# Weight loads staged in a second SBUF region for most stages, with the attention buffers re-placed to make room

A Trainium2 kernel in raw Bass, reviewed for correctness before it was run.

## The reference

~~~python
import math
import jax, jax.numpy as jnp
from jax import lax
import numpy as np
D_MODEL = 1024
BATCH = 1
SEQ = 512
DEPTH = 2
MIX_WIDTH = D_MODEL
HEAD_DIM = 64
N_HEADS_DIFF = MIX_WIDTH // (4 * HEAD_DIM)
N_HEADS_FOX = MIX_WIDTH // (2 * HEAD_DIM)
DIFF_WIDTH = N_HEADS_DIFF * 2 * HEAD_DIM
FOX_WIDTH = N_HEADS_FOX * HEAD_DIM
IN_WIDTH = 3 * DIFF_WIDTH + 3 * FOX_WIDTH + N_HEADS_FOX
ROT_DIM = HEAD_DIM // 4
ROPE_THETA = 500000.0
Q_BLOCK = 128
D_FF = ((8 * D_MODEL // 3 + 255) // 256) * 256
EPS = 1e-6
NEG_INF = -1e30
def rms_norm(x, g):
    xf = x.astype(jnp.float32)
    y = xf * lax.rsqrt(jnp.mean(xf * xf, axis=-1, keepdims=True) + EPS)
    return (y * g.astype(jnp.float32)).astype(x.dtype)
def rotary_tables(positions, dtype):
    inv_freq = 1.0 / (ROPE_THETA ** (jnp.arange(0, ROT_DIM, 2, dtype=jnp.float32) / ROT_DIM))
    ang = positions.astype(jnp.float32)[..., None] * inv_freq
    cos = jnp.cos(ang)[:, :, None, :].astype(dtype)
    sin = jnp.sin(ang)[:, :, None, :].astype(dtype)
    return cos, sin
def partial_rotary(t, cos, sin):
    half = ROT_DIM // 2
    t1, t2, rest = t[..., :half], t[..., half:ROT_DIM], t[..., ROT_DIM:]
    return jnp.concatenate([t1 * cos - t2 * sin, t2 * cos + t1 * sin, rest], axis=-1)
def diff_attention(q, k, v, lam):
    b, s = q.shape[0], q.shape[1]
    nb = s // Q_BLOCK
    scale = HEAD_DIM ** -0.5
    q_blocks = q.reshape(b, nb, Q_BLOCK, N_HEADS_DIFF, 2, HEAD_DIM).swapaxes(0, 1)
    k_pos = jnp.arange(s)
    def block(args):
        i, qi = args
        q_pos = i * Q_BLOCK + jnp.arange(Q_BLOCK)
        causal = q_pos[:, None] >= k_pos[None, :]
        logits = jnp.einsum('bqhmd,bkhmd->bhmqk', qi, k).astype(jnp.float32) * scale
        logits = jnp.where(causal, logits, NEG_INF)
        p = jax.nn.softmax(logits, axis=-1)
        p = p[:, :, 0] - lam * p[:, :, 1]
        return jnp.einsum('bhqk,bkhe->bqhe', p.astype(v.dtype), v)
    o = lax.map(block, (jnp.arange(nb), q_blocks))
    return o.swapaxes(0, 1).reshape(b, s, N_HEADS_DIFF, 2 * HEAD_DIM)
def forgetting_attention(q, k, v, log_f):
    b, s = q.shape[0], q.shape[1]
    nb = s // Q_BLOCK
    scale = HEAD_DIM ** -0.5
    c = jnp.cumsum(log_f, axis=1)
    c_k = c.transpose(0, 2, 1)[:, :, None, :]
    q_blocks = q.reshape(b, nb, Q_BLOCK, N_HEADS_FOX, HEAD_DIM).swapaxes(0, 1)
    c_blocks = c.reshape(b, nb, Q_BLOCK, N_HEADS_FOX).swapaxes(0, 1)
    k_pos = jnp.arange(s)
    def block(args):
        i, qi, ci = args
        q_pos = i * Q_BLOCK + jnp.arange(Q_BLOCK)
        causal = q_pos[:, None] >= k_pos[None, :]
        decay = ci.transpose(0, 2, 1)[..., None] - c_k
        logits = jnp.einsum('bqhd,bkhd->bhqk', qi, k).astype(jnp.float32) * scale + decay
        logits = jnp.where(causal, logits, NEG_INF)
        p = jax.nn.softmax(logits, axis=-1)
        return jnp.einsum('bhqk,bkhd->bqhd', p.astype(v.dtype), v)
    o = lax.map(block, (jnp.arange(nb), q_blocks, c_blocks))
    return o.swapaxes(0, 1).reshape(b, s, N_HEADS_FOX, HEAD_DIM)
def first_inputs(seed: int = 0) -> dict:
    key = jax.random.key(seed)
    ks = jax.random.split(key, 16)
    f32 = jnp.float32
    def nrm(k, shape, scale):
        return jax.random.normal(k, shape, f32) * scale
    def gain(k, n):
        return 1.0 + 0.05 * jax.random.normal(k, (DEPTH, n), f32)
    return {
        "x": nrm(ks[0], (BATCH, SEQ, D_MODEL), 1.0),
        "positions": jnp.broadcast_to(jnp.arange(SEQ, dtype=jnp.int32), (BATCH, SEQ)),
        "attn_pre_g": gain(ks[1], D_MODEL),
        "w_in": nrm(ks[2], (DEPTH, D_MODEL, IN_WIDTH), D_MODEL ** -0.5),
        "forget_bias": jax.random.uniform(ks[3], (DEPTH, N_HEADS_FOX), f32, 1.0, 6.0),
        "lam_q1": nrm(ks[4], (DEPTH, HEAD_DIM), 0.1),
        "lam_k1": nrm(ks[5], (DEPTH, HEAD_DIM), 0.1),
        "lam_q2": nrm(ks[6], (DEPTH, HEAD_DIM), 0.1),
        "lam_k2": nrm(ks[7], (DEPTH, HEAD_DIM), 0.1),
        "diff_sub_g": gain(ks[8], 2 * HEAD_DIM),
        "w_out": nrm(ks[9], (DEPTH, MIX_WIDTH, D_MODEL), MIX_WIDTH ** -0.5),
        "attn_post_g": gain(ks[10], D_MODEL),
        "ffn_pre_g": gain(ks[11], D_MODEL),
        "w_gate": nrm(ks[12], (DEPTH, D_MODEL, D_FF), D_MODEL ** -0.5),
        "w_up": nrm(ks[13], (DEPTH, D_MODEL, D_FF), D_MODEL ** -0.5),
        "w_down": nrm(ks[14], (DEPTH, D_FF, D_MODEL), D_FF ** -0.5),
        "ffn_post_g": gain(ks[15], D_MODEL),
    }
def first_block(x, positions, attn_pre_g, w_in, forget_bias, lam_q1, lam_k1, lam_q2, lam_k2,
              diff_sub_g, w_out, attn_post_g, ffn_pre_g, w_gate, w_up, w_down, ffn_post_g):
    b, s, _ = x.shape
    f32 = jnp.float32
    cos, sin = rotary_tables(positions, x.dtype)
    split_at = [DIFF_WIDTH, 2 * DIFF_WIDTH, 3 * DIFF_WIDTH,
                3 * DIFF_WIDTH + FOX_WIDTH, 3 * DIFF_WIDTH + 2 * FOX_WIDTH,
                3 * DIFF_WIDTH + 3 * FOX_WIDTH]
    for l in range(DEPTH):
        h = rms_norm(x, attn_pre_g[l])
        proj = h @ w_in[l]
        qa, ka, va, qb, kb, vb, f_logit = jnp.split(proj, split_at, axis=-1)
        qa = partial_rotary(qa.reshape(b, s, 2 * N_HEADS_DIFF, HEAD_DIM), cos, sin)
        ka = partial_rotary(ka.reshape(b, s, 2 * N_HEADS_DIFF, HEAD_DIM), cos, sin)
        qa = qa.reshape(b, s, N_HEADS_DIFF, 2, HEAD_DIM)
        ka = ka.reshape(b, s, N_HEADS_DIFF, 2, HEAD_DIM)
        va = va.reshape(b, s, N_HEADS_DIFF, 2 * HEAD_DIM)
        lam_init = 0.8 - 0.6 * math.exp(-0.3 * l)
        lam = (jnp.exp(jnp.sum(lam_q1[l].astype(f32) * lam_k1[l].astype(f32)))
               - jnp.exp(jnp.sum(lam_q2[l].astype(f32) * lam_k2[l].astype(f32)))
               + lam_init)
        oa = diff_attention(qa, ka, va, lam)
        oa = rms_norm(oa, diff_sub_g[l]) * (1.0 - lam_init)
        log_f = jax.nn.log_sigmoid(f_logit.astype(f32) + forget_bias[l].astype(f32))
        ob = forgetting_attention(qb.reshape(b, s, N_HEADS_FOX, HEAD_DIM),
                                  kb.reshape(b, s, N_HEADS_FOX, HEAD_DIM),
                                  vb.reshape(b, s, N_HEADS_FOX, HEAD_DIM), log_f)
        mixed = jnp.concatenate([oa.reshape(b, s, DIFF_WIDTH), ob.reshape(b, s, FOX_WIDTH)], axis=-1)
        x = x + rms_norm(mixed @ w_out[l], attn_post_g[l])
        h = rms_norm(x, ffn_pre_g[l])
        y = (jax.nn.silu(h @ w_gate[l]) * (h @ w_up[l])) @ w_down[l]
        x = x + rms_norm(y, ffn_post_g[l])
    return x
DEPTH_2 = 1
SB_HEADS = 8
SB_HEAD_DIM = 64
SB_WIDTH = SB_HEADS * SB_HEAD_DIM
HG_HEADS = 4
HG_KEY_DIM = 128
HG_VAL_DIM = 128
HG_KEY_WIDTH = HG_HEADS * HG_KEY_DIM
HG_WIDTH = HG_HEADS * HG_VAL_DIM
HG_CHUNK = 64
MIX_WIDTH_2 = SB_WIDTH + HG_WIDTH
FFN_HIDDEN = -(-8 * D_MODEL // (3 * 256)) * 256
IN_SIZES = (SB_WIDTH, SB_WIDTH, SB_WIDTH, HG_KEY_WIDTH, HG_KEY_WIDTH,
            HG_WIDTH, HG_WIDTH, D_MODEL, D_MODEL)
IN_WIDTH_2 = sum(IN_SIZES)
def rms_norm_2(x, g):
    xf = x.astype(jnp.float32)
    y = xf * lax.rsqrt(jnp.mean(xf * xf, axis=-1, keepdims=True) + EPS)
    return (y * g.astype(jnp.float32)).astype(x.dtype)
def split_cols(t, sizes):
    idx, acc = [], 0
    for s in sizes[:-1]:
        acc += s
        idx.append(acc)
    return jnp.split(t, idx, axis=-1)
def stick_breaking_attention(q, k, v):
    seq = q.shape[2]
    scale = SB_HEAD_DIM ** -0.5
    outs = []
    for blk in range(seq // Q_BLOCK):
        t0 = blk * Q_BLOCK
        end = t0 + Q_BLOCK
        qb, kb, vb = q[:, :, t0:end], k[:, :, :end], v[:, :, :end]
        z = jnp.einsum('bhtd,bhsd->bhts', qb, kb).astype(jnp.float32) * scale
        t_idx = t0 + jnp.arange(Q_BLOCK)[:, None]
        s_idx = jnp.arange(end)[None, :]
        causal = s_idx < t_idx
        sp = jnp.where(causal, jax.nn.softplus(z), 0.0)
        rest = lax.cumsum(sp, axis=3, reverse=True) - sp
        w = jnp.where(causal, jnp.exp(jax.nn.log_sigmoid(z) - rest), 0.0)
        outs.append(jnp.einsum('bhts,bhsd->bhtd', w.astype(vb.dtype), vb))
    return jnp.concatenate(outs, axis=2)
def hgrn2_mixer(q_in, f_in, i_in, g_in, lb, norm_g):
    B, S, _ = q_in.shape
    n_chunks = S // HG_CHUNK
    f = lb + (1.0 - lb) * jax.nn.sigmoid(f_in.astype(jnp.float32))
    log_f = jnp.log(f)
    key = 1.0 - f
    q = jax.nn.silu(q_in.astype(jnp.float32))
    val = i_in.astype(jnp.float32)
    def to_chunks(t):
        return t.reshape(B, n_chunks, HG_CHUNK, HG_HEADS, -1).transpose(1, 0, 3, 2, 4)
    mask = jnp.tril(jnp.ones((HG_CHUNK, HG_CHUNK), dtype=bool))[:, :, None]
    def step(state, xs):
        qc, kc, vc, gc = xs
        b = jnp.cumsum(gc, axis=2)
        diff = b[:, :, :, None, :] - b[:, :, None, :, :]
        decay = jnp.exp(jnp.where(mask, diff, -jnp.inf))
        attn = jnp.einsum('bhtk,bhsk,bhtsk->bhts', qc, kc, decay)
        o_intra = jnp.einsum('bhts,bhsv->bhtv', attn, vc)
        o_inter = jnp.einsum('bhtk,bhkv->bhtv', qc * jnp.exp(b), state)
        b_last = b[:, :, -1:, :]
        new_state = jnp.exp(b_last[:, :, 0, :])[..., None] * state + \
            jnp.einsum('bhsk,bhsv->bhkv', kc * jnp.exp(b_last - b), vc)
        return new_state, o_intra + o_inter
    s0 = jnp.zeros((B, HG_HEADS, HG_KEY_DIM, HG_VAL_DIM), jnp.float32)
    _, o = lax.scan(step, s0, (to_chunks(q), to_chunks(key), to_chunks(val), to_chunks(log_f)))
    o = o.transpose(1, 0, 3, 2, 4).reshape(B, S, HG_HEADS, HG_VAL_DIM)
    o = rms_norm_2(o, norm_g)
    gate = jax.nn.silu(g_in.astype(jnp.float32)).reshape(B, S, HG_HEADS, HG_VAL_DIM)
    return (o * gate).reshape(B, S, HG_WIDTH).astype(q_in.dtype)
def hybrid_layer(x, norm1_g, w_in, q_norm_g, k_norm_g, lb, hg_norm_g, w_branch, w_out,
                 norm2_g, w_gate, w_up, w_down):
    B, S, _ = x.shape
    xn = rms_norm_2(x, norm1_g)
    proj = xn @ w_in
    q_sb, k_sb, v_sb, q_hg, f_hg, i_hg, g_hg, gate_sb, gate_hg = split_cols(proj, IN_SIZES)
    def heads(t):
        return t.reshape(B, S, SB_HEADS, SB_HEAD_DIM).transpose(0, 2, 1, 3)
    q = rms_norm_2(heads(q_sb), q_norm_g)
    k = rms_norm_2(heads(k_sb), k_norm_g)
    o_sb = stick_breaking_attention(q, k, heads(v_sb))
    o_sb = o_sb.transpose(0, 2, 1, 3).reshape(B, S, SB_WIDTH)
    o_hg = hgrn2_mixer(q_hg, f_hg, i_hg, g_hg, lb, hg_norm_g)
    y_sb = o_sb @ w_branch[:SB_WIDTH]
    y_hg = o_hg @ w_branch[SB_WIDTH:]
    mixed = jax.nn.sigmoid(gate_sb) * y_sb + jax.nn.sigmoid(gate_hg) * y_hg
    h = x + mixed @ w_out
    hn = rms_norm_2(h, norm2_g)
    ffn = (jax.nn.silu(hn @ w_gate) * (hn @ w_up)) @ w_down
    return h + ffn
def second_inputs(seed: int = 0) -> dict:
    key = jax.random.key(seed)
    ks = jax.random.split(key, 13)
    n = jax.random.normal
    f32 = jnp.float32
    return {
        "x": n(ks[0], (BATCH, SEQ, D_MODEL), f32),
        "norm1_g": 1.0 + 0.02 * n(ks[1], (DEPTH_2, D_MODEL), f32),
        "w_in": n(ks[2], (DEPTH_2, D_MODEL, IN_WIDTH_2), f32) * D_MODEL ** -0.5,
        "q_norm_g": 1.0 + 0.02 * n(ks[3], (DEPTH_2, SB_HEAD_DIM), f32),
        "k_norm_g": 1.0 + 0.02 * n(ks[4], (DEPTH_2, SB_HEAD_DIM), f32),
        "lb_table": 0.5 * n(ks[5], (DEPTH_2 + 1, HG_KEY_WIDTH), f32),
        "hg_norm_g": 1.0 + 0.02 * n(ks[6], (DEPTH_2, HG_VAL_DIM), f32),
        "w_branch": n(ks[7], (DEPTH_2, MIX_WIDTH_2, D_MODEL), f32) * SB_WIDTH ** -0.5,
        "w_out": n(ks[8], (DEPTH_2, D_MODEL, D_MODEL), f32) * D_MODEL ** -0.5,
        "norm2_g": 1.0 + 0.02 * n(ks[9], (DEPTH_2, D_MODEL), f32),
        "w_ffn_gate": n(ks[10], (DEPTH_2, D_MODEL, FFN_HIDDEN), f32) * D_MODEL ** -0.5,
        "w_ffn_up": n(ks[11], (DEPTH_2, D_MODEL, FFN_HIDDEN), f32) * D_MODEL ** -0.5,
        "w_ffn_down": n(ks[12], (DEPTH_2, FFN_HIDDEN, D_MODEL), f32) * FFN_HIDDEN ** -0.5,
    }
def second_block(x, norm1_g, w_in, q_norm_g, k_norm_g, lb_table, hg_norm_g, w_branch, w_out,
              norm2_g, w_ffn_gate, w_ffn_up, w_ffn_down):
    lower_bounds = jnp.cumsum(jax.nn.softmax(lb_table.astype(jnp.float32), axis=0), axis=0)
    h = x
    for layer in range(DEPTH_2):
        h = hybrid_layer(h, norm1_g[layer], w_in[layer], q_norm_g[layer], k_norm_g[layer],
                         lower_bounds[layer], hg_norm_g[layer], w_branch[layer], w_out[layer],
                         norm2_g[layer], w_ffn_gate[layer], w_ffn_up[layer], w_ffn_down[layer])
    return h
def setup_inputs(seed=0):
    out = dict(first_inputs(seed))
    for name, value in second_inputs(seed + 1).items():
        if name != "x":
            out[name + "_2"] = value
    return out
def reference(
    x, positions, attn_pre_g, w_in, forget_bias, lam_q1, lam_k1, lam_q2, lam_k2, diff_sub_g,
    w_out, attn_post_g, ffn_pre_g, w_gate, w_up, w_down, ffn_post_g, norm1_g_2, w_in_2,
    q_norm_g_2, k_norm_g_2, lb_table_2, hg_norm_g_2, w_branch_2, w_out_2, norm2_g_2,
    w_ffn_gate_2, w_ffn_up_2, w_ffn_down_2,
):
    x = first_block(
        x, positions, attn_pre_g, w_in, forget_bias, lam_q1, lam_k1, lam_q2, lam_k2, diff_sub_g,
        w_out, attn_post_g, ffn_pre_g, w_gate, w_up, w_down, ffn_post_g,
    )
    return second_block(
        x, norm1_g_2, w_in_2, q_norm_g_2, k_norm_g_2, lb_table_2, hg_norm_g_2, w_branch_2,
        w_out_2, norm2_g_2, w_ffn_gate_2, w_ffn_up_2, w_ffn_down_2,
    )
_drawn_inputs = setup_inputs
def setup_inputs(seed=0):
    import zlib
    import numpy as np
    out = dict(_drawn_inputs(seed))
    spreads = {}
    factors = {'norm1_g_2': 8.0,
     'q_norm_g_2': 26.425,
     'k_norm_g_2': 27.515,
     'lb_table_2': 8.0,
     'hg_norm_g_2': 8.0,
     'norm2_g_2': 7.617}
    for name, (base, spread) in spreads.items():
        noise = np.random.default_rng([zlib.crc32(name.encode()), seed]).standard_normal(out[name].shape)
        drawn = base * np.exp(spread * noise) if base else spread * noise
        out[name] = __import__('jax').numpy.asarray(drawn.astype(out[name].dtype))
    for name, factor in factors.items():
        out[name] = (out[name] * factor).astype(out[name].dtype)
    return out
~~~

## The kernel before

This version passed the check below.

Parts that the change does not touch are left out, as marked.

~~~python
import math
from contextlib import ExitStack
import numpy as np
import concourse.bass as bass
from concourse import mybir
F32 = mybir.dt.float32
F32R = mybir.dt.float32r
BF16 = mybir.dt.bfloat16
I32 = mybir.dt.int32
ALU = mybir.AluOpType
ACT = mybir.ActivationFunctionType
AX = mybir.AxisListType
P = 128
SEQ = 512
D = 1024
DEPTH = 2
T = SEQ // P
KD = D // P
CW = 512
F = 2816
KF = F // P
HD = 64
NEG = -1.0e30
EPS = 1e-6
ROT = 8
THETA = 500000.0
LAM_INIT = [0.8 - 0.6 * math.exp(-0.3 * l) for l in range(DEPTH)]
R = 4
JOIN, TURN, PRODUCT, OUTPUT = 2, 5, 6, 7
PROBS = TURN + 1
LEVELS = 7
EXP_TABLE = "natural_log_exp_and_others"
TWO_PI = []
# ... lines 34 to 41 left out
ROUND = 1.5 * 2 ** 23
# ... lines 43 to 61 left out
UPTO = 0
AFTER = LEVELS + 1
BEFORE = LEVELS + 2
ONES = LEVELS + 3
STAGES = []
# ... lines 67 to 74 left out
LAPS = dict(STAGES)
FFN_SEEN = {"ffn0": 0, "ffn1": 11, "ffn2": 22}
SETS = {"in": (3, 3), "out": (1, 1), "ffn": (0, 0), "down": (1, 1), "in2": (1, 1), "branch": (2, 2), "out2": (1, 0)}
# ... lines 78 to 83 left out
WOVEN = range(2, 11)
SB_UNITS, HG_UNITS = 32, 16
SB_AFTER, HG_AFTER = 4, 3
SIDE = [[] for _ in range(4 * len(WOVEN))]
# ... lines 88 to 94 left out
STEPS_OF = {"turn": 1, "sb": 3, "gates": 4, "hg": 7}
DOWN_SUBS = [2] * 7 + [1, 1] + [2] * 3
assert sum(DOWN_SUBS) == KF
def build(nc, x, positions, attn_pre_g, w_in, forget_bias, lam_q1, lam_k1, lam_q2, lam_k2, diff_sub_g,
# ... lines 99 to 102 left out
    with ctx:
        def sb(name, shape, dt=F32, scope=ctx):
            return scope.enter_context(nc.sbuf_tensor(name, shape, dt))
        def sem(name):
            return ctx.enter_context(nc.semaphore(name))
        X = sb("X", [P, T, D])
# ... lines 109 to 114 left out
        SUMS = sums_r[:, :, :].bitcast(F32)
        PAIRS = sb("PAIRS", [P, LEVELS + 1, P], BF16)
# ... lines 117 to 120 left out
        GR = sb("GR", [P, D], F32R, gr)
        gr.close()
        G = sb("G", [P, D])
# ... lines 124 to 147 left out
        ht_hi = sb("ht_hi", [P, KF, SEQ], F32R, r2)
        ht_lo = sb("ht_lo", [P, KF, SEQ], F32R, r2)
        silu_g = sb("silu_g", [P, 2, SEQ], F32, r2)
        h_tmp = sb("h_tmp", [P, SEQ], F32, r2)
        r2.close()
        r2r = ExitStack()
        R2R = sb("R2R", [P, 28672], F32R, r2r)
        r2r.close()
        R2 = sb("R2", [P, 28672])
        def at1(a, *dims):
            return view(R1, a, dims)
        def at2(a, *dims):
            return view(R2, a, dims)
        def at2r(a, *dims):
            return view(R2R, a, dims)
        def view(tensor, a, dims):
            n = int(np.prod(dims))
            ap = tensor[:, a:a + n]
            if len(dims) == 2:
                return ap.rearrange("p (a b) -> p a b", b=dims[1])
            if len(dims) == 3:
                return ap.rearrange("p (a b c) -> p a b c", b=dims[1], c=dims[2])
            return ap
        XN = at2(0, T, D)
        QA = at2(0, T, CW)
        KA = at2(2048, T, CW)
        MIX = XN
        VA = at2(4096, T, CW)
        QB = at2(6160, T, 8, 66)
        KB = at2(8272, T, 8, 66)
        VB = at2(10384, T, 8, 65)
        QAT = (at2(12464, 4, SEQ), at2(23216, 4, SEQ))
        KAT = at2(14512, 4, SEQ)
        prob = at2(16560, PROBS, SEQ)
        probT = at2(20144, 2, SEQ)
        f_rows = at2(21168, 1, SEQ)[0:16, 0, :]
        SQ = at2(21168, T, CW)
        rot = at2(16560, 4, T, ROT * 8)
        QBT = at1(0, 8, SEQ)
        KBT = at1(4096, 8, SEQ)
        YG_out = at2(4096, T, D)
        YG_down = at1(0, T, D)
        junk_down = at1(4096, T, CW)
        QST = (at2(4096, 4, SEQ), at2(24064, 4, SEQ))
        KST = at2(6144, 4, SEQ)
        VS = at2(8192, T, CW)
        QS, KS = at2(10240, T, CW), at2(12288, T, CW)
        SQ2 = at2(15872, T, CW)
        sb_l = [at2(10240 + 512 * n, 1, SEQ)[:, 0, :] for n in range(6)]
        sp_hi, sp_lo = at2r(13312, 2, 1280), at2r(26112, 2, 1280)
        sp_f = view(G, 0, (2, SEQ))
        QHT, KHT = at2(15872, 4, SEQ), at2(17920, 4, SEQ)
        VAL, GG = at2(19968, T, CW), at2(22016, T, CW)
        GATE_SB = at2(24064, T, D)
        NE = LEVELS + 2
        LOGF = at2r(4096, T, CW)
        logf_lo = (view(GR, 0, (T, P)), view(GR, T * P, (T, P)), at2r(12672, T, P), at2r(28160, T, P))
        q_sig, logf_t, g_sig = at2(6144, 4, SEQ), at2(8448, 4, SEQ), at2(10496, T, CW)
# ... lines 206 to 212 left out
        GATE_HG = (at2(13824, T, CW), at2(6144, T, CW))
# ... lines 214 to 223 left out
        PS = ctx.enter_context(nc.psum_tensor("PS", [P, 8, 512], F32))
# ... lines 225 to 245 left out
        lb_max, lb_exp = sem("lb_max"), sem("lb_exp")
        sig_done, qk_copied, qk_sq, log_done, f_sum = (sem(n) for n in ("sig_done", "qk_copied", "qk_sq", "log_done", "f_sum"))
        z_mm, l_done, sp_done, rest_mm, arg_done, w_exp, w_mask, av_mm, av_ev = (
            sem(n) for n in ("z_mm", "l_done", "sp_done", "rest_mm", "arg_done", "w_exp", "w_mask", "av_mm", "av_ev"))
        e_mm, e_exp, after_mm, after_exp, qe_done, ke_done, a_mm, a_sum, ket_mm, ket_ev, kv_mm, state_done, oh_mm, oh_ev = (
            sem(n) for n in ("e_mm", "e_exp", "after_mm", "after_exp", "qe_done", "ke_done", "a_mm", "a_sum", "ket_mm",
                             "ket_ev", "kv_mm", "state_done", "oh_mm", "oh_ev"))
        in2_tile, in2_ev, lf_mm, lf_act, lf_dve, gate_sig = (
            sem(n) for n in ("in2_tile", "in2_ev", "lf_mm", "lf_act", "lf_dve", "gate_sig"))
        a_read, joined, diff_sq, diff_rstd = sem("a_read"), sem("joined"), sem("diff_sq"), sem("diff_rstd")
        y_sb_done, final_ready = sem("y_sb_done"), sem("final_ready")
        const_total = []
        TS_OF = {"in0": 0, "out0": 1, "ffn0": 2, "in1": 3, "out1": 4, "ffn1": 5, "in2": 6, "branch2": 7, "out2": 8, "ffn2": 9}
        weights = {}
        for l in range(DEPTH):
            weights[f"in{l}"] = w_in[l]
            weights[f"out{l}"] = w_out[l]
            weights[f"ffn{l}"] = (w_gate[l], w_up[l])
            weights[f"down{l}"] = w_down[l]
        weights["in2"] = w_in_2[0]
        weights["branch2"] = w_branch_2[0]
        weights["out2"] = w_out_2[0]
        weights["ffn2"] = (w_ffn_gate_2[0], w_ffn_up_2[0])
        weights["down2"] = w_ffn_down_2[0]
        def is_down(stage):
            return stage.startswith("down")
        def first_set(stage):
            return 1 if is_down(stage) else 0
        def is_ffn(stage):
            return stage.startswith("ffn")
        TAIL = 1
        TILED = ["out0", "down0", "out1", "down1", "out2", "down2"]
        def wait_tile(engine, stage, t):
            if t < T - 1:
                engine.wait_ge(tile_done, (T - 1) * TILED.index(stage) + t + 1)
            else:
                engine.wait_ge(w_used, 4 * (LAP0[stage] + LAPS[stage]))
        DIFF_SUMS, DIFF_ROOT = 43, 49
        def lap_subs(stage, lap3):
            return DOWN_SUBS[4 * lap3:4 * lap3 + 4] if is_down(stage) else [2] * 4
        items1 = []
        for h in range(4):
            cols = slice(h * P, (h + 1) * P)
            items1 += [(QA[:, :, cols], P, [q[:, h, :] for q in QAT], one_head[:, 0, :]), (KA[:, :, cols], P, KAT[:, h, :], 1.0)]
        for h in range(8):
            items1 += [(QB[:, :, h, :], 66, QBT[0:66, h, :], HD ** -0.5), (KB[:, :, h, :], 66, KBT[0:66, h, :], 1.0)]
        items2 = []
        for h in range(4):
            cols = slice(h * P, (h + 1) * P)
# ... lines 295 to 305 left out
        hg_units = [(i, h) for i in range(T) for h in range(4)]
        psum_e = PS[:, 4:6, :].rearrange("p b (l t) -> p (b l) t", t=P)
        psum_a = PS[:, 6, :].rearrange("p (l t) -> p l t", t=P)
        dtot = small[:, 4, 28:32]
        n_states = 4 * (T - 1)
        def states_before(u):
            return min(u, n_states)
        def in2_slot(j):
            return (LAP0["in2"] + WOVEN[0] + j // 4, j % 4) if j < 4 * len(WOVEN) else (LAP0["branch2"], j - 4 * len(WOVEN))
        def wait_in2(engine, c, t):
            if t < T - 1:
                engine.wait_ge(in2_tile, (T - 1) * (c - WOVEN[0]) + t + 1)
            else:
                engine.wait_ge(w_used, 4 * (LAP0["in2"] + c) + 4)
        block = ctx.enter_context(nc.Block())
        @block.sync
        def _(sp):
            for t in range(T):
                sp.dma_start(X[:, t, :], x[0, t * P:(t + 1) * P, :]).then_inc(x_in[t], 16)
            def load_lap(stage, lap, chunk, lap3):
                row = P * sum(sum(lap_subs(stage, before)) for before in range(lap3))
                for r, subs in enumerate(lap_subs(stage, lap3)):
                    rows = slice(row, row + subs * P)
                    row += subs * P
                    if lap is not None:
                        sp.wait_ge(w_used, 4 * (lap - 1) + r + 1)
                    if is_ffn(stage):
                        gate, up = weights[stage]
                        half = CW // 2
                        sp.dma_start(raw[:, r, :, 0:half],
                                     gate[rows, bass.ds(chunk * half, half)].rearrange("(k p) n -> p k n", p=P)
                                     ).then_inc(raw_in[r], 16)
                        sp.dma_start(raw[:, r, :, half:CW],
                                     up[rows, bass.ds(chunk * half, half)].rearrange("(k p) n -> p k n", p=P)
                                     ).then_inc(up_in[r], 16)
                    else:
                        sp.dma_start(raw[:, r, 0:subs, :],
                                     weights[stage][rows, bass.ds(chunk * CW, CW)].rearrange("(k p) n -> p k n", p=P)
                                     ).then_inc(raw_in[r], 16)
            load_lap("in0", None, 0, 0)
            loads = [
                (sums_f, sums), (causal_f, causal), (pairs_f, pairs),
                (pos_i, positions[0].rearrange("(t p) -> p t", p=P)), (freq, inv_freq.partition_broadcast(P)),
                (gcol[:, 3, :], attn_pre_g[1].rearrange("(k p) -> p k", p=P)),
                (gcol[:, 6, :], norm1_g_2[0].rearrange("(k p) -> p k", p=P)),
                (gcol[:, 9, :], norm2_g_2[0].rearrange("(k p) -> p k", p=P)),
                (gcol[:, 7, 4:5], hg_norm_g_2[0].unsqueeze(1)),
                (lbc[:, 0:2, :], lb_table_2.rearrange("l (h p) -> p l h", p=P)),
            ]
            for l in range(DEPTH):
                loads += [
                    (fw_raw[:, l], w_in[l][:, 3072:3080].rearrange("(k p) n -> p k n", p=P)),
                    (fbias[:, l, :], forget_bias[l].partition_broadcast(P)),
                    (gcol[:, 3 * l + 2, :], ffn_pre_g[l].rearrange("(k p) -> p k", p=P)),
                    (gcol[:, 3 * l + 1, 0:1], diff_sub_g[l].unsqueeze(1)),
                ]
                for n, v in enumerate((lam_q1, lam_k1, lam_q2, lam_k2)):
                    loads.append((lam_in[:, 4 * l + n, :], v[l].partition_broadcast(P)))
            for n in range(2):
                loads.append((qkg[64 * n:64 * n + 64, 0:1], q_norm_g_2[0].unsqueeze(1)))
                loads.append((qkg[64 * n:64 * n + 64, 1:2], k_norm_g_2[0].unsqueeze(1)))
            for dst, src in loads:
                sp.dma_start(dst, src, allow_slow_non_contiguous=True).then_inc(const_in, 16)
            const_total.append(16 * len(loads))
            sp.dma_start(G[:, :], attn_post_g[0].partition_broadcast(P)).then_inc(gain_in, 16)
            for stage, laps in STAGES:
                first = 1 if stage == "in0" else 0
                if is_down(stage):
                    with sp.Fori(0, 2) as chunk:
                        for lap3 in range(3):
                            load_lap(stage, LAP0[stage] + chunk * 3 + lap3, chunk, lap3)
                else:
                    with sp.Fori(first, laps) as chunk:
                        load_lap(stage, LAP0[stage] + chunk, chunk, 0)
            sp.wait_ge(final_ready, 1)
            sp.dma_start(out[0, :, 0:CW].rearrange("(t p) n -> p t n", p=P), X[:, :, 0:CW]).then_inc(out_done, 16)
            for t in range(T):
                sp.wait_ge(final_ready, t + 2)
                sp.dma_start(out[0, t * P:(t + 1) * P, CW:D], X[:, t, CW:D]).then_inc(out_done, 16)
            sp.wait_ge(out_done, 16 * (T + 1))
        @block.gpsimd
        def _(pool):
            def lo_slot(lap, r):
                pool.wait_ge(hi_ready, 4 * lap + r + 1)
                nc.gpsimd.tensor_tensor(w_lo[:, r], raw[:, r], w_hi[:, r].bitcast(F32), ALU.subtract).then_inc(lo_ready, 1)
            def lo_lap(stage, lap, lap3):
                for r, subs in enumerate(lap_subs(stage, lap3)):
                    pool.wait_ge(hi_ready, 4 * lap + r + 1)
                    nc.gpsimd.tensor_tensor(w_lo[:, r, 0:subs, :], raw[:, r, 0:subs, :],
                                            w_hi[:, r, 0:subs, :].bitcast(F32), ALU.subtract).then_inc(lo_ready, 1)
            for stage, laps in STAGES:
                if is_down(stage):
                    with pool.Fori(0, 2) as chunk:
                        for lap3 in range(3):
                            lo_lap(stage, LAP0[stage] + chunk * 3 + lap3, lap3)
                elif stage in ("out0", "out1"):
                    l = int(stage[-1])
                    lo_lap(stage, LAP0[stage], 0)
                    mixed = MIX[:, :, 0:CW]
                    pool.wait_ge(o_norm, n_out * l + n_join)
                    nc.gpsimd.tensor_tensor(SQ, mixed, mixed, ALU.mult).then_inc(diff_sq, 1)
                    pool.wait_ge(diff_rstd, l + 1)
                    for t in range(T):
                        row = MIX[:, t, 0:CW].rearrange("p (h d) -> p h d", h=4)
                        nc.gpsimd.tensor_tensor(row, row, small[:, 5, 4 * t:4 * t + 4].unsqueeze(2).to_broadcast([P, 4, P]),
                                                ALU.mult).then_inc(xn_ready, 1)
                    lo_lap(stage, LAP0[stage] + 1, 0)
                elif stage == "in2":
                    for lap in range(WOVEN[0]):
                        lo_lap(stage, LAP0[stage] + lap, 0)
                    for j in range(3):
                        lo_slot(*in2_slot(j))
                    for m, side in enumerate(SIDE):
                        for kind, u in side:
                            if kind == "sb" and u >= 3 and u - 3 < len(units2):
                                v = u - 3
                                pool.wait_ge(w_exp, v + 1)
                                diag = sb_l[v % 6][:, 0:P]
                                nc.gpsimd.tensor_tensor(diag, diag, SUMS[:, BEFORE, :], ALU.mult).then_inc(w_mask, 1)
                            if kind == "hg" and u < len(hg_units):
                                i, h = hg_units[u]
# ... lines 427 to 437 left out
                                    ALU.mult).then_inc(ke_done, 1)
                        lo_slot(*in2_slot(m + 3))
                    lo_slot(*in2_slot(len(SIDE) + 3))
                elif stage == "branch2":
                    lo_lap(stage, LAP0[stage] + 1, 0)
                else:
                    with pool.Fori(0, laps) as chunk:
                        lo_lap(stage, LAP0[stage] + chunk, 0)
        @block.scalar
        def _(act):
            steps = [0]
            roots = [0]
            def link(ins):
                steps[0] += 1
                ins.then_inc(act_step, 1)
                act.wait_ge(act_step, steps[0])
            def hi_lap(stage, lap, lap3=0, ffn_lap=None, slots=range(R)):
                for r in slots:
                    subs = lap_subs(stage, lap3)[r]
                    act.wait_ge(raw_in[r], 16 * lap + 16)
                    if is_ffn(stage):
                        act.wait_ge(up_in[r], 16 * ffn_lap + 16)
                    if not (isinstance(lap, int) and lap == 0):
                        act.wait_ge(w_used, 4 * (lap - 1) + r + 1)
                    nc.scalar.activation(w_hi[:, r, 0:subs, :], raw[:, r, 0:subs, :], ACT.Copy).then_inc(hi_ready, 1)
            def hi_first(stage, slots=range(R)):
                hi_lap(stage, LAP0[stage], 0, FFN_SEEN.get(stage), slots)
            def transposed_hi(stage, late=R):
                ts = TS_OF[stage]
                for k in range(KD):
                    if k >= 4 and late + k - 4 < R:
                        hi_first(stage, [late + k - 4])
                    act.wait_ge(ts_mm, KD * ts + k + 1)
                    nc.scalar.activation(xt_hi[:, k, :], PS[:, 4 + k % 4, :], ACT.Copy,
                                         scale=gcol[:, ts, k:k + 1]).then_inc(ts_hi, 1)
            def first_root(n, count):
                link(nc.scalar.activation(small[:, 3, 0:n], small[:, 0, 0:n], ACT.Ln, scale=1.0 / count, bias=EPS))
                roots[0] += 1
                nc.scalar.activation(small[:, 1, 0:n], small[:, 3, 0:n], ACT.Exp, scale=-0.5).then_inc(y0_ready, 1)
            def norm_tile(n, t):
                if n == 0:
                    act.wait_ge(x_in[t], 16)
                else:
                    act.wait_ge(x_ready, 4 * (n - 1) + t + 1)
                nc.scalar.activation(XN[:, t, :], X[:, t, :], ACT.Square,
                                     accum_out=small[:, 0, t:t + 1]).then_inc(sq_done, 1)
                act.wait_ge(sq_done, 4 * n + t + 1)
                link(nc.scalar.activation(small[:, 3, t:t + 1], small[:, 0, t:t + 1], ACT.Ln, scale=1.0 / D, bias=EPS))
                nc.scalar.activation(small[:, 1, t:t + 1], small[:, 3, t:t + 1], ACT.Exp, scale=-0.5).then_inc(y0_ready, 1)
                roots[0] += 1
            def post_tile(stage, n_post, t, junk):
                first = first_set(stage)
                wait_tile(act, stage, t)
                if t == 0:
                    act.wait_ge(evac[first], SET0[stage][first] + 1)
                nc.scalar.activation(junk[:, t, :], PS[:, 4 * (1 - first) + t, :], ACT.Square,
                                     accum_out=ssq[:, 1, t:t + 1]).then_inc(half_sq, 1)
# ... lines 495 to 507 left out
            for dst, src in ((ident[:, :], identity), (gcol[:, 0, :], attn_pre_g[0].rearrange("(k p) -> p k", p=P))):
                act.dma_start(dst, src, allow_slow_non_contiguous=True).then_inc(first_in, 16)
            act.preload_act_table_set(EXP_TABLE)
            for t in range(T):
# ... lines 512 to 530 left out
            def attention1(l):
# ... lines 532 to 535 left out
                act.wait_ge(f_mm, l + 1)
                nc.scalar.activation(f_rows, PS[0:16, 0, :], ACT.Copy).then_inc(f_copied, 1)
                act.wait_ge(f_biased, l + 1)
                link(nc.scalar.activation(fy[:, 1], fy[:, 0], ACT.Abs))
# ... lines 540 to 546 left out
                for u in range(len(units1) + TURN):
                    v = u - TURN
                    if v >= 0 and has_output[v]:
# ... lines 550 to 554 left out
                        nc.scalar.activation(probT[:, n % 2, 0:P * (i + 1)], PS[:, 4 + n % 2, 0:P * (i + 1)],
                                             ACT.Copy).then_inc(pt_ev, 1)
                    if u < len(units1):
                        kind, (h, m), i = units1[u]
                        act.wait_ge(max_done, b + u + 1)
                        if u >= PROBS and has_output[u - PROBS]:
                            act.wait_ge(pt_mm, bo + outputs(u - PROBS))
                        elif u >= PROBS:
                            act.wait_ge(joined, bj + joins(u - PROBS + 1))
                        elif l and u == 0:
                            act.wait_ge(pt_mm, bo)
# ... lines 566 to 571 left out
            def product_with_post(stage, n_post, next_stage, junk):
# ... lines 573 to 576 left out
                for t in range(T):
                    last = nc.scalar.activation(junk[:, t, :], PS[:, 4 * first + t, :], ACT.Square,
                                                accum_out=ssq[:, 0, t:t + 1])
                last.then_inc(evac[first], 1)
                for lap in range(laps + 1, 2 * laps):
                    hi_lap(stage, LAP0[stage] + lap, lap % laps)
# ... lines 583 to 614 left out
            for n in range(2):
# ... lines 616 to 619 left out
                first_root(32, HD)
            def hi_slot(lap, r):
                act.wait_ge(raw_in[r], 16 * lap + 16)
                act.wait_ge(w_used, 4 * (lap - 1) + r + 1)
                nc.scalar.activation(w_hi[:, r], raw[:, r], ACT.Copy).then_inc(hi_ready, 1)
            def turn_side(n):
                if n % 2 == 0:
# ... lines 627 to 645 left out
            def gates_side():
# ... lines 647 to 657 left out
                for h in range(4):
                    act.wait_ge(lf_mm, h + 1)
                    nc.scalar.activation(LOGF[:, :, h * P:(h + 1) * P], PS[:, 4 + h, :].rearrange("p (t d) -> p t d", d=P),
                                         ACT.Copy).then_inc(lf_act, 1)
            def hg_side(u):
                w = u - 2
                if 0 <= w < len(hg_units):
                    i, h = hg_units[w]
                    act.wait_ge(oh_mm, w + 1)
                    nc.scalar.activation(SQ3, PS[:, 7, 0:P], ACT.Square, accum_out=small[:, 0, w:w + 1])
                    nc.scalar.activation(MIX[:, i, CW + h * P:CW + (h + 1) * P], PS[:, 7, 0:P], ACT.Copy).then_inc(oh_ev, 1)
                    if h == 3:
                        act.wait_ge(oh_ev, w + 1)
# ... lines 671 to 685 left out
                if 0 <= v < n_states:
                    act.wait_ge(ket_mm, v + 1)
                    nc.scalar.activation(hg_ket[:, v % 2, :], PS[:, 7, 256:256 + P], ACT.Copy).then_inc(ket_ev, 1)
            for m, side in enumerate(SIDE):
                for kind, n in side:
# ... lines 691 to 703 left out
            for n in range(2):
                half = GATE_SB[:, :, n * CW:(n + 1) * CW]
                nc.scalar.activation(half, half, ACT.Sigmoid).then_inc(gate_sig, 1)
                nc.scalar.activation(GATE_HG[n], GATE_HG[n], ACT.Sigmoid).then_inc(gate_sig, 1)
                if n == 0:
# ... lines 709 to 720 left out
        def _(dve):
            V = nc.vector
# ... lines 723 to 738 left out
            def norm_tile(n, t):
                dve.wait_ge(sq_done, 4 * n + t + 1)
                link(V.tensor_scalar(small[:, 2, t:t + 1], small[:, 0, t:t + 1], 1.0 / D, EPS, ALU.mult, ALU.add))
                link(refine(slice(t, t + 1)))
                V.tensor_scalar(XN[:, t, :], X[:, t, :], small[:, 5, t:t + 1], None, ALU.mult).then_inc(xn_ready, 1)
            def norm_follows(n, before):
                for t in range(T + 1):
# ... lines 746 to 749 left out
            def transposed_lo(stage):
                ts = TS_OF[stage]
                for k in range(KD):
                    dve.wait_ge(ts_hi, KD * ts + k + 1)
                    V.scalar_tensor_tensor(xt_lo[:, k, :], PS[:, 4 + k % 4, :], gcol[:, ts, k:k + 1],
                                           xt_hi[:, k, :].bitcast(F32), ALU.mult, ALU.subtract).then_inc(ts_lo, 1)
            def chunk_done(stage, lap):
                dve.wait_ge(w_used, 4 * (LAP0[stage] + lap) + 4)
            def banks(s):
                return PS[:, 4 * s:4 * s + 4, :]
# ... lines 760 to 824 left out
            def attention1(l):
                stage = f"in{l}"
                dst = (QA, KA, None, QB[:, :, :, 0:HD], KB[:, :, :, 0:HD], VB[:, :, :, 0:HD])
                for c in range(6):
# ... lines 829 to 835 left out
                    elif c > 2:
                        V.tensor_copy(dst[c], heads(src, 8)).then_inc(evac[c % 2], 1)
                    else:
                        link(V.tensor_copy(dst[c], src))
# ... lines 840 to 849 left out
                for n, (src, rows, to, scale) in enumerate(items1):
                    if n == 8:
                        dve.wait_ge(c_mm, l + 1)
                        c_sum = PS[:, 0, 0:T * 8].rearrange("p (t h) -> p t h", h=8)
                        V.tensor_scalar(QB[:, :, :, 64], c_sum, 8.0, None, ALU.mult)
                        V.tensor_scalar(KB[:, :, :, 65], c_sum, -1.0, None, ALU.mult).then_inc(c_placed, 1)
                    if n % 2:
                        dve.wait_ge(tr_mm, len(items1) * l + n + 1)
                        V.tensor_scalar(to, PS[0:rows, 2 + n % 6, :], scale, None, ALU.mult).then_inc(tr_dve, 1)
                b, bo = len(units1) * l, n_out * l
                for u in range(len(units1) + OUTPUT):
# ... lines 861 to 880 left out
                    if 0 <= v < len(units1) and units1[v][0] == "diff" and has_output[v]:
# ... lines 882 to 886 left out
                        V.scalar_tensor_tensor(prob[:, v % PROBS, 0:n], prob[:, v % PROBS, 0:n], mixc[:, pair:pair + 1],
                                               prob[:, (v - 1) % PROBS, 0:n], ALU.mult, ALU.add).then_inc(joined, 1)
                    if 0 <= u - DIFF_SUMS < T:
                        t = u - DIFF_SUMS
# ... lines 891 to 900 left out
            def product_with_post(stage, n_post, yg):
                first = first_set(stage)
                def tile(t):
# ... lines 904 to 909 left out
                    else:
                        ins.then_inc(evac[1 - first], 1)
                        dve.wait_ge(evac[1 - first], SET0[stage][1 - first] + 1)
                    link(refine(slice(t, t + 1)))
                    V.scalar_tensor_tensor(X[:, t, :], yg[:, t, :], small[:, 5, t:t + 1], X[:, t, :], ALU.mult,
# ... lines 915 to 917 left out
                V.tensor_tensor(yg[:, :, 0:CW], banks(first), G[:, 0:CW].unsqueeze(1).to_broadcast([P, T, CW]),
                                ALU.mult).then_inc(yg_done, 1)
                dve.wait_ge(evac[first], SET0[stage][first] + 1)
                V.tensor_scalar(vbase[:, :], ssq[:, 0, :], 1.0 / D, EPS, ALU.mult, ALU.add).then_inc(base_ready, 1)
                dve.wait_ge(base_ready, n_post + 1)
                norm_follows(n_post + 1, tile)
            def swiglu(stage):
                seen = FFN_SEEN[stage]
                def chunk_body(c, s):
                    dve.wait_ge(silu_done, seen + c + 1)
                    for j in range(2):
# ... lines 929 to 932 left out
                        dve.wait_ge(h_mul, n + 1)
                        V.tensor_scalar(ht_hi[:, 2 * c + j, :], h_tmp[:, :], 1.0, None, ALU.mult).then_inc(h_hi, 1)
                        dve.wait_ge(h_hi, n + 1)
                        V.tensor_tensor(ht_lo[:, 2 * c + j, :], h_tmp[:, :], ht_hi[:, 2 * c + j, :].bitcast(F32),
# ... lines 937 to 972 left out
            def turn_side(n):
                src, rows, to, scale = items2[n]
                if n % 2:
                    dve.wait_ge(tr_mm, 2 * len(items1) + n + 1)
                    V.tensor_scalar(to, PS[:, 4 + n % 4, :], scale, None, ALU.mult).then_inc(tr_dve, 1)
                yield
            def sb_side(u):
# ... lines 980 to 1009 left out
            def gates_side():
# ... lines 1011 to 1013 left out
                link(V.tensor_scalar(KHT, logf_t, -1.0, 1.0, ALU.mult, ALU.add))
                V.tensor_scalar(logf_t, logf_t, 2.0 ** -62, None, ALU.max).then_inc(f_sum, 1)
                link(V.tensor_tensor(QHT, QHT, q_sig, ALU.mult))
                dve.wait_ge(sig_done, 3)
# ... lines 1018 to 1023 left out
            def hg_side(u):
# ... lines 1025 to 1037 left out
                for half in range(2):
                    if 0 <= v < len(hg_units):
                        ls = slice(4 * half, 4 * half + 4)
                        dve.wait_ge(a_mm, 2 * v + half + 1)
                        V.tensor_tensor(hg_a[:, ls, :], psum_a, PAIRS[:, ls, :], ALU.mult).then_inc(a_read, 1)
                        if half == 1:
# ... lines 1044 to 1093 left out
            for q in range(4):
                cols = slice((q // 2) * CW, (q // 2 + 1) * CW)
                gate = GATE_HG[q // 2] if q % 2 else GATE_SB[:, :, cols]
                dve.wait_ge(gate_sig, q + 1)
                dve.wait_ge(w_used, 4 * LAP0["branch2"] + 2 * q + 2)
                V.tensor_tensor(gate, gate, banks(q % 2), ALU.mult).then_inc(evac[q % 2], 1)
                if q % 2:
                    dve.wait_ge(evac[1], SET0["branch2"][1] + q // 2 + 1)
                    for t in range(T):
                        ins = V.tensor_tensor(GATE_SB[:, t, cols], GATE_SB[:, t, cols], gate[:, t, :], ALU.add)
# ... lines 1104 to 1108 left out
            def out2_tile(t):
                wait_tile(dve, "out2", t)
                V.tensor_tensor(X[:, t, CW:D], X[:, t, CW:D], PS[:, 4 + t, :], ALU.add).then_inc(x_ready, 1)
            norm_follows(5, out2_tile)
# ... lines 1113 to 1120 left out
        def _(pe):
# ... lines 1122 to 1126 left out
            def turn(stage, k, t):
                ins = nc.tensor.transpose(PS[:, 4 + k % 4, t * P:(t + 1) * P],
                                          SOURCE[stage][:, t, k * P:(k + 1) * P], ident[:, :])
                if t == T - 1:
                    ins.then_inc(ts_mm, 1)
            def transposed_start(stage):
                if SET0[stage][1]:
                    pe.wait_ge(evac[1], SET0[stage][1])
                for t in range(T):
                    pe.wait_ge(xn_ready, T * TS_OF[stage] + t + 1)
                    for k in range(4):
                        turn(stage, k, t)
            def transposed_next(stage, k):
                if k < 4:
                    pe.wait_ge(ts_lo, KD * TS_OF[stage] + k + 1)
                    for t in range(T):
                        turn(stage, k + 4, t)
            SOURCE = {"in0": XN, "ffn0": XN, "in1": XN, "ffn1": XN, "in2": XN, "ffn2": XN,
# ... lines 1145 to 1149 left out
            def use_slot(r, sub, out_banks, a_hi, a_lo, start, stop):
# ... lines 1151 to 1154 left out
                return last
            def token_chunk(stage, lap, s, laps, first, tiled=False):
                a_hi, a_lo = (ht_hi, ht_lo) if is_down(stage) else (xt_hi, xt_lo)
                kn = KF if is_down(stage) else KD
                tail = (laps - 1, TAIL) if tiled else (laps, 0)
                k = 0
                for lap3 in range(laps):
                    for r, subs in enumerate(lap_subs(stage, lap3)):
                        if (lap3, r) >= tail:
                            break
                        pe.wait_ge(lo_ready, 4 * (lap + lap3) + r + 1)
                        for sub in range(subs):
                            if first and not is_down(stage):
                                pe.wait_ge(ts_lo, KD * TS_OF[stage] + k + 1)
                            if first and is_down(stage) and k >= KF - 4:
                                pe.wait_ge(h_lo, KF * (TILED.index(stage) // 2) + k + 1)
# ... lines 1171 to 1180 left out
                for t in range(T):
                    tok = slice(t * P, (t + 1) * P)
                    k = k0
                    for r in range(tail[1], R):
                        if t == 0:
                            pe.wait_ge(lo_ready, 4 * (lap + laps - 1) + r + 1)
                        for sub in range(lap_subs(stage, laps - 1)[r]):
                            last = three(PS[:, 4 * s + t, :], a_hi[:, k, tok], a_lo[:, k, tok], w_hi[:, r, sub, :],
# ... lines 1189 to 1212 left out
            def swiglu(stage):
                seen = FFN_SEEN[stage]
                def chunk(c, s, first):
                    if not (isinstance(c, int) and c < 2):
                        pe.wait_ge(h_mul, 2 * (seen + c) - 2)
                    elif c == 0:
                        pe.wait_ge(evac[0], SET0[stage][0])
                    for r in range(R):
                        pe.wait_ge(lo_ready, 4 * (LAP0[stage] + c) + r + 1)
                        for sub in range(2):
                            k = 2 * r + sub
                            if first:
                                pe.wait_ge(ts_lo, KD * TS_OF[stage] + k + 1)
                            for j in range(4):
                                cols = slice(j * P, (j + 1) * P)
# ... lines 1228 to 1332 left out
            def in2_products(c, r):
                tiles = [(sub, t) for sub in range(2) for t in range(T)]
                if r == R - 1:
                    tiles = [(sub, t) for t in range(T) for sub in range(2)]
                pe.wait_ge(lo_ready, 4 * (LAP0["in2"] + c) + r + 1)
                for sub, t in tiles:
                    k = 2 * r + sub
# ... lines 1340 to 1355 left out
            def turn_steps(n):
                pe.wait_ge(evac[1], SET0["branch2"][1])
                pe.wait_ge(qk2_done, n % 2 + 1)
                transpose_item(n, 2 * len(items1), items2, 4 + n % 4, 4)
# ... lines 1360 to 1410 left out
            def hg_steps(u):
# ... lines 1412 to 1448 left out
                for half in range(2):
                    if 0 <= v < len(hg_units):
# ... lines 1451 to 1454 left out
                        if 2 * v + half >= 1:
                            pe.wait_ge(a_read, 2 * v + half)
                        for l in range(4 * half, 4 * half + 4):
                            kk = KHT[:, hv, tok] if l == 0 else hg_k[v % 2][:, l - 1, :]
# ... lines 1459 to 1518 left out
_INS = ["x", "positions", "attn_pre_g", "w_in", "forget_bias", "lam_q1", "lam_k1", "lam_q2", "lam_k2", "diff_sub_g",
# ... lines 1520 to 1522 left out
def kernel(**inputs):
# ... lines 1524 to 1531 left out
    for name, a in arrays.items():
        args.append(nc.dram_tensor(name, a.shape, mybir.dt.from_np(a.dtype), kind="ExternalInput").ap())
    args.append(nc.dram_tensor("out_0", (1, SEQ, D), F32, kind="ExternalOutput").ap())
# ... lines 1535 to 1538 left out
~~~

## The change

The change lets weight DMAs run further ahead of the TensorEngine. Outside "in2", "branch2" and "out2", weights land in `raw_far`, a free 4096-column stretch at the end of R2. A slot can then be refilled once GpSimd has formed its low part (`lo_ready`), without waiting for the matmuls (`w_used`). `QAT[1]` and `prob` move over dead attention data to clear the stretch, and the first "ffn2" lap is loaded early, as soon as the "out2" source has been transposed.

~~~diff
--- before.py
+++ after.py
@@ -168,18 +168,19 @@
             if len(dims) == 3:
                 return ap.rearrange("p (a b c) -> p a b c", b=dims[1], c=dims[2])
             return ap
         XN = at2(0, T, D)
+        raw_far = at2(24576, R, 2, CW)
         QA = at2(0, T, CW)
         KA = at2(2048, T, CW)
         MIX = XN
         VA = at2(4096, T, CW)
         QB = at2(6160, T, 8, 66)
         KB = at2(8272, T, 8, 66)
         VB = at2(10384, T, 8, 65)
-        QAT = (at2(12464, 4, SEQ), at2(23216, 4, SEQ))
+        QAT = (at2(12464, 4, SEQ), at2(16560, 4, SEQ))
         KAT = at2(14512, 4, SEQ)
-        prob = at2(16560, PROBS, SEQ)
+        prob = at2(6160, PROBS, SEQ)
         probT = at2(20144, 2, SEQ)
         f_rows = at2(21168, 1, SEQ)[0:16, 0, :]
         SQ = at2(21168, T, CW)
         rot = at2(16560, 4, T, ROT * 8)
@@ -266,8 +267,11 @@
         weights["branch2"] = w_branch_2[0]
         weights["out2"] = w_out_2[0]
         weights["ffn2"] = (w_ffn_gate_2[0], w_ffn_up_2[0])
         weights["down2"] = w_ffn_down_2[0]
+        IN_PLACE = ("in2", "branch2", "out2")
+        def raw_of(stage):
+            return raw if stage in IN_PLACE else raw_far
         def is_down(stage):
             return stage.startswith("down")
         def first_set(stage):
             return 1 if is_down(stage) else 0
@@ -326,21 +330,26 @@
                 row = P * sum(sum(lap_subs(stage, before)) for before in range(lap3))
                 for r, subs in enumerate(lap_subs(stage, lap3)):
                     rows = slice(row, row + subs * P)
                     row += subs * P
-                    if lap is not None:
+                    if stage in IN_PLACE:
                         sp.wait_ge(w_used, 4 * (lap - 1) + r + 1)
+                    elif stage == "ffn2" and isinstance(chunk, int):
+                        sp.wait_ge(ts_mm, KD * TS_OF["out2"] + KD)
+                    elif lap is not None:
+                        sp.wait_ge(lo_ready, 4 * (lap - 1) + r + 1)
+                    dst = raw_of(stage)
                     if is_ffn(stage):
                         gate, up = weights[stage]
                         half = CW // 2
-                        sp.dma_start(raw[:, r, :, 0:half],
+                        sp.dma_start(dst[:, r, :, 0:half],
                                      gate[rows, bass.ds(chunk * half, half)].rearrange("(k p) n -> p k n", p=P)
                                      ).then_inc(raw_in[r], 16)
-                        sp.dma_start(raw[:, r, :, half:CW],
+                        sp.dma_start(dst[:, r, :, half:CW],
                                      up[rows, bass.ds(chunk * half, half)].rearrange("(k p) n -> p k n", p=P)
                                      ).then_inc(up_in[r], 16)
                     else:
-                        sp.dma_start(raw[:, r, 0:subs, :],
+                        sp.dma_start(dst[:, r, 0:subs, :],
                                      weights[stage][rows, bass.ds(chunk * CW, CW)].rearrange("(k p) n -> p k n", p=P)
                                      ).then_inc(raw_in[r], 16)
             load_lap("in0", None, 0, 0)
             loads = [
@@ -374,8 +383,11 @@
                     with sp.Fori(0, 2) as chunk:
                         for lap3 in range(3):
                             load_lap(stage, LAP0[stage] + chunk * 3 + lap3, chunk, lap3)
                 else:
+                    if stage == "ffn2":
+                        load_lap(stage, LAP0[stage], 0, 0)
+                        first = 1
                     with sp.Fori(first, laps) as chunk:
                         load_lap(stage, LAP0[stage] + chunk, chunk, 0)
             sp.wait_ge(final_ready, 1)
             sp.dma_start(out[0, :, 0:CW].rearrange("(t p) n -> p t n", p=P), X[:, :, 0:CW]).then_inc(out_done, 16)
@@ -390,9 +402,9 @@
                 nc.gpsimd.tensor_tensor(w_lo[:, r], raw[:, r], w_hi[:, r].bitcast(F32), ALU.subtract).then_inc(lo_ready, 1)
             def lo_lap(stage, lap, lap3):
                 for r, subs in enumerate(lap_subs(stage, lap3)):
                     pool.wait_ge(hi_ready, 4 * lap + r + 1)
-                    nc.gpsimd.tensor_tensor(w_lo[:, r, 0:subs, :], raw[:, r, 0:subs, :],
+                    nc.gpsimd.tensor_tensor(w_lo[:, r, 0:subs, :], raw_of(stage)[:, r, 0:subs, :],
                                             w_hi[:, r, 0:subs, :].bitcast(F32), ALU.subtract).then_inc(lo_ready, 1)
             for stage, laps in STAGES:
                 if is_down(stage):
                     with pool.Fori(0, 2) as chunk:
@@ -458,9 +470,9 @@
                     if is_ffn(stage):
                         act.wait_ge(up_in[r], 16 * ffn_lap + 16)
                     if not (isinstance(lap, int) and lap == 0):
                         act.wait_ge(w_used, 4 * (lap - 1) + r + 1)
-                    nc.scalar.activation(w_hi[:, r, 0:subs, :], raw[:, r, 0:subs, :], ACT.Copy).then_inc(hi_ready, 1)
+                    nc.scalar.activation(w_hi[:, r, 0:subs, :], raw_of(stage)[:, r, 0:subs, :], ACT.Copy).then_inc(hi_ready, 1)
             def hi_first(stage, slots=range(R)):
                 hi_lap(stage, LAP0[stage], 0, FFN_SEEN.get(stage), slots)
             def transposed_hi(stage, late=R):
                 ts = TS_OF[stage]
~~~

## The check

The check is the build for the chip, then a run in the instruction-level simulator with its race detector on. The run must end, and the outputs must be finite and agree with the reference within bounds. The ways it can end:

A. it passes
B. a data race: two accesses to the same memory (SBUF, PSUM or DRAM) that nothing orders, a PSUM bank conflict among them
C. a semaphore race: a wait that different increments can meet, or an increment or clear that is not ordered with a wait and can change what the wait sees
D. deadlock or hang: instructions wait on each other for ever, whether the build finds the cycle, the simulator stops, or the run times out
E. NaN or inf turns up in an output or on the way
F. wrong values: finite, but they differ from the reference by more than the check allows
G. a read of memory that was never written or still holds another tile's data, or an access out of bounds
H. the build refuses the kernel: no space, an operand or instruction that the hardware rules do not allow, or a check of the builder such as low-precision accumulation
I. the chip stops the program with an error

## The review, before the run

**Extent and aliases of `raw_far`.** `at2(24576, R, 2, CW)` covers 24576..28672, exactly the end of R2.
- In the FFN stages `ht_hi`, `ht_lo`, `silu_g` and `h_tmp` total 24064 columns, so they stay below it if they open the scope.
- In the first block the only visible overlap was the old `QAT[1]` (23216..25264), which moved.
- In the second block `QST[1]`, `sp_lo`, `GATE_SB` and a `logf_lo` piece overlap it, and those stages keep `raw`.
- The homes of `sums_f`, `pairs_f`, `fw_raw` and the "out" junk are not shown. This is a residual risk.

**`prob` at 6160..9232, over QB and part of KB.** ACT writes `prob` only after `max_done`. DVE reaches its unit loop after finishing `items1`, whose last odd item waits for all 24 `tr_mm`, so PE has already read QB and KB. VB starts at 10384 and VA ends at 6144, so both are clear. `YG_out` (4096..8192) is written after the first lap of the out product at the earliest, behind every `prob` read. Safe.

**`QAT[1]` at 16560..18608, over `rot`.** The visible DVE code and the chunk evacuations place rotary work ahead of the transposes that feed ACT's write. `probT` starts at 20144. Safe as far as shown.

**Ordinary refill.** ACT reads `raw_far` and raises `hi_ready`. GpSimd then reads it and raises `lo_ready`. SP waits for `lo_ready, 4 * (lap - 1) + r + 1`. Four increments per lap in program order match, including the three-lap down loops and in0's loop from chunk 1. `w_hi` and `w_lo` are still protected, because ACT waits on `w_used` before `hi_ready`. This path also proves that the previous `raw_in[r]` increment was consumed.

**Into in2.** SP waits on `w_used` of down1's last lap, so `raw` is free and the counter is settled. Safe.

**First ffn2 lap.** The wait is `ts_mm, KD * TS_OF["out2"] + KD`, which is 72. That is the last out2 transpose, so the `GATE_SB` data is dead and the bytes are free.

The semaphore is a separate question. This DMA increments the same `raw_in[r]` as out2's second lap. Call that lap L:
- SP issues lap L slot r after `w_used >= 4*(L-1)+r+1`, meaning PE has used lap L-1.
- By slot 3 of lap L, PE has used every transposed k of out2, so `ts_mm` is already at least 72 and the new wait does not hold SP back.
- SP therefore issues ffn2 lap L+1 on `raw_in[0..3]` directly behind it.
- ACT's wait for lap L is `raw_in[r] >= 16*L+16`. The counter is at 16L, and two DMAs of 16 may both be outstanding.

Nothing seen by SP includes ACT's lap-L wait. `w_used` of lap L-1 follows only ACT's lap L-1 work, and `ts_mm` is earlier still. ACT's threshold can therefore be met by lap L+1's increment, or by a mix of both.

The Trainium skill's "DMA: Bandwidth & Descriptors" page says DMAs on one queue do not complete in FIFO order, and asks for one semaphore per in-flight slot. Before the change, `w_used` of lap L, slot r closed this. Now the destinations are distinct but the semaphore is shared. `up_in` has no such overlap, since its previous use was in ffn1.

On likely timing lap L lands first and the values come out right, so wrong numbers are unlikely. An ordering-based detector should still object. A wait on `hi_ready` or `lo_ready` of out2's last lap, slot r, or a separate semaphore, would order it.

**Other checks.** There is no wait cycle: out2's transposes need nothing from ffn2 loads. `first = 1` skips the hand-issued ffn2 lap exactly once. Shapes, dtypes and arithmetic are unchanged.

**Least trusted place:** `elif stage == "ffn2" and isinstance(chunk, int)`, together with the shared `raw_in[r]`.

Chances: A 26%, B 12%, C 52%, D 3%, E 1%, F 2%, G 2%, H 2%, I 0%.

Forecast: C

## The result

The version failed with a semaphore race.

~~~text
SemaphoreRace: SP (I-729) increments semaphore 106:raw_in0 from 1040 to 1056 and is not ordered after Activation (I-3982)'s wait for it >= 1040, which can be met by SP (I-701) (incremented it to 1040) and also by this update: on hardware the wait may pass after either.
~~~

## The repair

A later version passed the same check. Against the failing version:

~~~diff
--- before.py
+++ after.py
@@ -329,18 +329,19 @@
             def load_lap(stage, lap, chunk, lap3):
                 row = P * sum(sum(lap_subs(stage, before)) for before in range(lap3))
                 for r, subs in enumerate(lap_subs(stage, lap3)):
                     rows = slice(row, row + subs * P)
                     row += subs * P
                     if stage in IN_PLACE:
                         sp.wait_ge(w_used, 4 * (lap - 1) + r + 1)
                     elif stage == "ffn2" and isinstance(chunk, int):
                         sp.wait_ge(ts_mm, KD * TS_OF["out2"] + KD)
+                        sp.wait_ge(hi_ready, 4 * (lap - 1) + r + 1)
                     elif lap is not None:
                         sp.wait_ge(lo_ready, 4 * (lap - 1) + r + 1)
                     dst = raw_of(stage)
                     if is_ffn(stage):
                         gate, up = weights[stage]
                         half = CW // 2
                         sp.dma_start(dst[:, r, :, 0:half],
                                      gate[rows, bass.ds(chunk * half, half)].rearrange("(k p) n -> p k n", p=P)
                                      ).then_inc(raw_in[r], 16)
~~~

## Why

**The fault.** The failing version loads the first "ffn2" lap early, behind this wait alone:

`sp.wait_ge(ts_mm, KD * TS_OF["out2"] + KD)`

That is 8 * 8 + 8 = 72, the last "out2" transpose. It shows that the old contents of the `raw_far` bytes are dead. It says nothing about the semaphore that the load raises. The load still ends in `.then_inc(raw_in[r], 16)`, the counter that every other lap uses.

**The numbers.** Each lap raises `raw_in[0]` once by 16; the `up` half of an FFN load goes to `up_in`. ACT waits with `act.wait_ge(raw_in[r], 16 * lap + 16)`. A wait for 1040 is therefore lap 64, and an increment from 1040 to 1056 is lap 65.

The widths place these laps. Each first-block layer has 6 + 2 + 11 + 6 = 25 laps, so the two layers take laps 0 to 49. "in2" has 11, "branch2" 2 and "out2" 2. Lap 64 is then the second lap of "out2", and lap 65 the first of "ffn2".

**The order of events.**
1. SP issues lap 64, slot 0, after `w_used` reaches 4 * 63 + 1 = 253. PE has then used slot 0 of lap 63.
2. SP issues the other three slots of lap 64, the last after `w_used` reaches 256.
3. SP waits for `ts_mm` 72 and issues lap 65, slot 0.

Neither `w_used` 256 nor `ts_mm` 72 follows ACT's wait for lap 64, slot 0. Both DMAs on `raw_in[0]` can therefore be outstanding when ACT waits for 1040. Either one can supply the increment that meets the wait, which is what the message says.

Before the change, SP waited for `w_used` 4 * 64 + 1 = 257 before this load. PE's use of lap 64, slot 0 comes after `lo_ready`, which comes after `hi_ready`, which comes after ACT's wait. The separate destination removed the need to wait for the matmul, but that wait had also been ordering the semaphore.

**The repair.** The only added line is

`sp.wait_ge(hi_ready, 4 * (lap - 1) + r + 1)`

For slot 0 it waits for 257. `hi_ready` rises four times a lap, in ACT's program order, so 257 is the end of ACT's conversion of lap 64, slot 0. That activation follows ACT's wait for 1040. Lap 65 therefore cannot raise `raw_in[0]` until that wait has been met by lap 64 alone.

This is a cure: the second DMA is issued only after the first has landed and been seen. `hi_ready` is enough, without `lo_ready`, because lap 64 sits in `raw` and lap 65 goes to `raw_far`. GpSimd may still be reading `raw`.

The `ts_mm` wait stays, for the bytes of `raw_far`. The ordinary `raw_far` path was already ordered: its wait on `lo_ready` of the previous lap lies behind ACT's wait. The moves of `QAT[1]` and `prob` needed no repair, since the later version passed with them unchanged.

**What is not settled.** The message names only `raw_in0`. Slots 1 to 3 have the same lines and the same gap, and the repair covers them, but no run shows them failing. Nor does a run show wrong values from the failing version.

## On a chip

It could do harm on a chip: if increments of the "ffn2" load fill the count first, ACT can convert a slot of `raw` before the second "out2" lap has fully landed, and the product can use stale weights. The Trainium skill's page "DMA: Bandwidth & Descriptors" supports this: it reports stale reads on trn2 when two DMAs in flight shared one semaphore. How often this kernel's timing would hit it is not shown.

## The review in hindsight

The review found the fault and chose the right letter. The deciding step was to treat the semaphore apart from the bytes: "The semaphore is a separate question. This DMA increments the same `raw_in[r]` as out2's second lap." It then asked what SP had observed on issuing the early lap, and found that "Nothing seen by SP includes ACT's lap-L wait." It also named the lost ordering: "Before the change, `w_used` of lap L, slot r closed this."

Its proposed fix, "A wait on `hi_ready` or `lo_ready` of out2's last lap, slot r", contains the wait that the repair adds. Its clearance of `up_in`, of the re-placed `prob` and `QAT[1]`, and of the ordinary refill path fits the later pass.

## What to carry to other kernels

When a buffer gets a second home so that a load can start earlier, list everything the old wait ordered: the bytes, and also the completion semaphore that the load raises. Where a consumer waits on one semaphore for each load separately, check that the issuer of the next load has seen the consumer's wait for the previous load pass, or has itself waited for the previous load's full count; otherwise the two DMAs in flight need separate semaphores. Check the boundary between stages first, where a special first trip replaces the steady-state wait with another one.
